# Rebasing the flow-control semaphores of the expert loop (gate/up read, activation transpose, output read) so that each starts from one credit

A Trainium2 kernel in raw Bass, reviewed for correctness before it was run.

## The reference

~~~python
import numpy as np
import jax
import jax.numpy as jnp
from jax import lax
D_MODEL = 1024
BATCH = 1
SEQ = 256
DEPTH = 1
SSM_EXPAND = 1
D_INNER = SSM_EXPAND * D_MODEL
SSM_HEAD_DIM = 64
SSM_HEADS = D_INNER // SSM_HEAD_DIM
SSM_GROUPS = 4
D_STATE = 128
CONV_K = 4
CONV_DIM = D_INNER + 2 * SSM_GROUPS * D_STATE
SSD_CHUNK = 128
DT_MIN = 1e-3
DT_MAX = 1e-1
NSA_HEAD_DIM = 64
NSA_HEADS = D_MODEL // NSA_HEAD_DIM
NSA_GROUPS = 4
NSA_REP = NSA_HEADS // NSA_GROUPS
NSA_WIDTH = NSA_HEADS * NSA_HEAD_DIM
NSA_KV_WIDTH = NSA_GROUPS * NSA_HEAD_DIM
CMP_BLOCK = 32
CMP_STRIDE = 16
CMP_HIDDEN = 2 * NSA_HEAD_DIM
SEL_BLOCK = 64
SEL_TOPN = 8
WINDOW = 256
Q_BLOCK = 64
N_EXPERTS = 32
TOP_K = 4
D_EXPERT = D_MODEL
SWIGLU_ALPHA = 1.702
SWIGLU_LIMIT = 7.0
NORM_EPS = 1e-5
IN_WIDTHS = (
    D_INNER,
    CONV_DIM,
    SSM_HEADS,
    NSA_WIDTH,
    NSA_KV_WIDTH, NSA_KV_WIDTH,
    NSA_KV_WIDTH, NSA_KV_WIDTH,
    NSA_KV_WIDTH, NSA_KV_WIDTH,
    3 * NSA_HEADS,
    2 * D_MODEL,
)
IN_DIM = int(sum(IN_WIDTHS))
IN_OFFSETS = [int(o) for o in np.cumsum(IN_WIDTHS)[:-1]]
kernel_name = 'hybrid_ssd_nsa_moe_block'
def rms_norm(x, w):
    xf = x.astype(jnp.float32)
    y = xf * lax.rsqrt(jnp.mean(xf * xf, axis=-1, keepdims=True) + NORM_EPS)
    return (y * w.astype(jnp.float32)).astype(x.dtype)
def masked_softmax(logits, mask):
    l = jnp.where(mask, logits.astype(jnp.float32), -jnp.inf)
    m = jnp.max(l, axis=-1, keepdims=True)
    m = jnp.where(jnp.isfinite(m), m, 0.0)
    e = jnp.where(mask, jnp.exp(l - m), 0.0)
    return e / jnp.maximum(jnp.sum(e, axis=-1, keepdims=True), 1e-30)
def segsum(a):
    t = a.shape[-1]
    cs = jnp.cumsum(a, axis=-1)
    diff = cs[..., :, None] - cs[..., None, :]
    return jnp.where(jnp.tril(jnp.ones((t, t), dtype=bool)), diff, -jnp.inf)
def ssd_chunked_scan(xh, dt, a, b_mat, c_mat):
    bsz, s, nh, hp = xh.shape
    nc = s // SSD_CHUNK
    def chunk(t):
        return t.reshape((bsz, nc, SSD_CHUNK) + t.shape[2:])
    xc = chunk(xh * dt[..., None])
    bc = chunk(b_mat)
    cc = chunk(c_mat)
    a_dt = jnp.moveaxis(chunk(dt * a), -1, 1)
    a_cs = jnp.cumsum(a_dt, axis=-1)
    decay_in = jnp.exp(segsum(a_dt))
    y_diag = jnp.einsum('bclhn,bcshn,bhcls,bcshp->bclhp', cc, bc, decay_in, xc)
    decay_to_end = jnp.exp(a_cs[..., -1:] - a_cs)
    states = jnp.einsum('bclhn,bhcl,bclhp->bchpn', bc, decay_to_end, xc)
    chunk_decay = jnp.exp(a_cs[..., -1])
    def step(carry, inp):
        st, dec = inp
        return carry * dec[..., None, None] + st, carry
    init = jnp.zeros((bsz, nh, hp, D_STATE), xc.dtype)
    _, prev = lax.scan(step, init, (jnp.moveaxis(states, 1, 0), jnp.moveaxis(chunk_decay, 2, 0)))
    prev = jnp.moveaxis(prev, 0, 1)
    y_off = jnp.einsum('bclhn,bchpn,bhcl->bclhp', cc, prev, jnp.exp(a_cs))
    return (y_diag + y_off).reshape(bsz, s, nh, hp)
def mamba2_mixer(z, xbc, dt_raw, conv_w, conv_b, dt_bias, a_log, d_skip, norm_w):
    bsz, s, _ = xbc.shape
    xbc = lax.conv_general_dilated(
        xbc, conv_w[:, None, :], window_strides=(1,), padding=[(CONV_K - 1, 0)],
        dimension_numbers=('NWC', 'WIO', 'NWC'), feature_group_count=CONV_DIM)
    xbc = jax.nn.silu(xbc + conv_b)
    xs, b_mat, c_mat = jnp.split(xbc, [D_INNER, D_INNER + SSM_GROUPS * D_STATE], axis=-1)
    f32 = jnp.float32
    xh = xs.reshape(bsz, s, SSM_HEADS, SSM_HEAD_DIM).astype(f32)
    rep = SSM_HEADS // SSM_GROUPS
    b_mat = jnp.repeat(b_mat.reshape(bsz, s, SSM_GROUPS, D_STATE), rep, axis=2).astype(f32)
    c_mat = jnp.repeat(c_mat.reshape(bsz, s, SSM_GROUPS, D_STATE), rep, axis=2).astype(f32)
    dt = jax.nn.softplus(dt_raw.astype(f32) + dt_bias.astype(f32))
    a = -jnp.exp(a_log.astype(f32))
    y = ssd_chunked_scan(xh, dt, a, b_mat, c_mat) + d_skip.astype(f32)[:, None] * xh
    y = y.reshape(bsz, s, D_INNER) * jax.nn.silu(z.astype(f32))
    yg = y.reshape(bsz, s, SSM_GROUPS, D_INNER // SSM_GROUPS)
    yg = yg * lax.rsqrt(jnp.mean(yg * yg, axis=-1, keepdims=True) + NORM_EPS)
    return (yg.reshape(bsz, s, D_INNER) * norm_w.astype(f32)).astype(z.dtype)
def compress_blocks(kv, pos, w1, w2):
    bsz, s = kv.shape[:2]
    n_cmp = (s - CMP_BLOCK) // CMP_STRIDE + 1
    idx = np.arange(n_cmp)[:, None] * CMP_STRIDE + np.arange(CMP_BLOCK)[None, :]
    blocks = kv[:, idx] + pos[None, None, :, None, :]
    flat = jnp.moveaxis(blocks, 3, 2).reshape(bsz, n_cmp, NSA_GROUPS, CMP_BLOCK * NSA_HEAD_DIM)
    return jax.nn.gelu(flat @ w1) @ w2
def nsa_mixer(q, k_cmp, v_cmp, k_sel, v_sel, k_win, v_win, gate_logits,
              cmp_pos_k, cmp_w1_k, cmp_w2_k, cmp_pos_v, cmp_w1_v, cmp_w2_v):
    bsz, s, _ = q.shape
    G, R, DH = NSA_GROUPS, NSA_REP, NSA_HEAD_DIM
    q = q.reshape(bsz, s, G, R, DH) * (DH ** -0.5)
    kvshape = (bsz, s, G, DH)
    k_cmp, v_cmp, k_sel, v_sel, k_win, v_win = [
        t.reshape(kvshape) for t in (k_cmp, v_cmp, k_sel, v_sel, k_win, v_win)]
    t_pos = jnp.arange(s)
    kc = compress_blocks(k_cmp, cmp_pos_k, cmp_w1_k, cmp_w2_k)
    vc = compress_blocks(v_cmp, cmp_pos_v, cmp_w1_v, cmp_w2_v)
    n_cmp = kc.shape[1]
    cmp_end = jnp.arange(n_cmp) * CMP_STRIDE + CMP_BLOCK - 1
    cmp_mask = cmp_end[None, :] <= t_pos[:, None]
    p_cmp = masked_softmax(jnp.einsum('bsgrd,bcgd->bgrsc', q, kc), cmp_mask)
    o_cmp = jnp.einsum('bgrsc,bcgd->bsgrd', p_cmp.astype(vc.dtype), vc)
    n_sel = s // SEL_BLOCK
    c_start = np.arange(n_cmp) * CMP_STRIDE
    s_start = np.arange(n_sel) * SEL_BLOCK
    overlap = (c_start[:, None] < s_start[None, :] + SEL_BLOCK) & (c_start[:, None] + CMP_BLOCK > s_start[None, :])
    imp = jnp.einsum('bgrsc,cj->bgsj', p_cmp, jnp.asarray(overlap, p_cmp.dtype))
    cur = t_pos // SEL_BLOCK
    j = jnp.arange(n_sel)[None, :]
    forced = (j == 0) | (j == cur[:, None]) | (j == cur[:, None] - 1)
    valid = j <= cur[:, None]
    imp = jnp.where(forced, jnp.inf, jnp.where(valid, imp, -jnp.inf))
    n_top = min(SEL_TOPN, n_sel)
    _, sel_idx = lax.top_k(imp, n_top)
    ks = jnp.transpose(k_sel.reshape(bsz, n_sel, SEL_BLOCK, G, DH), (0, 3, 1, 2, 4))
    vs = jnp.transpose(v_sel.reshape(bsz, n_sel, SEL_BLOCK, G, DH), (0, 3, 1, 2, 4))
    pad = ((0, 0), (WINDOW, 0), (0, 0), (0, 0))
    kwp = jnp.pad(k_win, pad)
    vwp = jnp.pad(v_win, pad)
    bi = jnp.arange(bsz)[:, None, None, None]
    gi = jnp.arange(G)[None, :, None, None]
    sb_off = jnp.arange(SEL_BLOCK)
    w_off = jnp.arange(Q_BLOCK + WINDOW)
    def query_block(i):
        q0 = i * Q_BLOCK
        qb = lax.dynamic_slice_in_dim(q, q0, Q_BLOCK, axis=1)
        tq = q0 + jnp.arange(Q_BLOCK)
        idx = lax.dynamic_slice_in_dim(sel_idx, q0, Q_BLOCK, axis=2)
        kg = ks[bi, gi, idx].reshape(bsz, G, Q_BLOCK, n_top * SEL_BLOCK, DH)
        vg = vs[bi, gi, idx].reshape(bsz, G, Q_BLOCK, n_top * SEL_BLOCK, DH)
        kpos = (idx[..., None] * SEL_BLOCK + sb_off).reshape(bsz, G, Q_BLOCK, n_top * SEL_BLOCK)
        smask = (kpos <= tq[None, None, :, None])[:, :, None]
        p_sel = masked_softmax(jnp.einsum('bqgrd,bgqmd->bgrqm', qb, kg), smask)
        o_sel = jnp.einsum('bgrqm,bgqmd->bqgrd', p_sel.astype(vg.dtype), vg)
        kw = lax.dynamic_slice_in_dim(kwp, q0, Q_BLOCK + WINDOW, axis=1)
        vw = lax.dynamic_slice_in_dim(vwp, q0, Q_BLOCK + WINDOW, axis=1)
        wpos = q0 - WINDOW + w_off
        wmask = (wpos[None, :] <= tq[:, None]) & (wpos[None, :] > tq[:, None] - WINDOW) & (wpos[None, :] >= 0)
        p_win = masked_softmax(jnp.einsum('bqgrd,bkgd->bgrqk', qb, kw), wmask)
        o_win = jnp.einsum('bgrqk,bkgd->bqgrd', p_win.astype(vw.dtype), vw)
        return o_sel, o_win
    o_sel, o_win = lax.map(query_block, jnp.arange(s // Q_BLOCK))
    o_sel = jnp.moveaxis(o_sel, 0, 1).reshape(bsz, s, G, R, DH)
    o_win = jnp.moveaxis(o_win, 0, 1).reshape(bsz, s, G, R, DH)
    g = jax.nn.sigmoid(gate_logits.reshape(bsz, s, G, R, 3))
    o = g[..., 0, None] * o_cmp + g[..., 1, None] * o_sel + g[..., 2, None] * o_win
    return o.reshape(bsz, s, NSA_WIDTH).astype(q.dtype)
def clamped_swiglu(h):
    x_glu = jnp.minimum(h[..., ::2], SWIGLU_LIMIT)
    x_lin = jnp.clip(h[..., 1::2], -SWIGLU_LIMIT, SWIGLU_LIMIT)
    return x_glu * jax.nn.sigmoid(SWIGLU_ALPHA * x_glu) * (x_lin + 1.0)
def moe_ffn(h, router_w, router_b, w_gate_up, b_gate_up, w_down, b_down):
    bsz, s, d = h.shape
    t = h.reshape(bsz * s, d)
    logits = (t @ router_w + router_b).astype(jnp.float32)
    top_v, top_i = lax.top_k(logits, TOP_K)
    top_w = jax.nn.softmax(top_v, axis=-1)
    combine = jnp.einsum('tk,tke->te', top_w, jax.nn.one_hot(top_i, N_EXPERTS, dtype=jnp.float32)).astype(h.dtype)
    out = jnp.zeros_like(t)
    for e in range(N_EXPERTS):
        a = clamped_swiglu(t @ w_gate_up[e] + b_gate_up[e])
        out = out + combine[:, e:e + 1] * (a @ w_down[e] + b_down[e])
    return out.reshape(bsz, s, d)
def setup_inputs(seed: int = 0) -> dict:
    key = jax.random.key(seed)
    ks = jax.random.split(key, 32)
    f32 = jnp.float32
    L = DEPTH
    def nrm(k, shape, scale):
        return jax.random.normal(k, shape, f32) * scale
    dt = jnp.exp(jax.random.uniform(ks[4], (L, SSM_HEADS), f32) * (np.log(DT_MAX) - np.log(DT_MIN)) + np.log(DT_MIN))
    return {
        'x': nrm(ks[0], (BATCH, SEQ, D_MODEL), 1.0),
        'mix_norm_w': 1.0 + nrm(ks[1], (L, D_MODEL), 0.05),
        'w_in': nrm(ks[2], (L, D_MODEL, IN_DIM), D_MODEL ** -0.5),
        'conv_w': nrm(ks[3], (L, CONV_K, CONV_DIM), CONV_K ** -0.5),
        'conv_b': nrm(ks[5], (L, CONV_DIM), 0.02),
        'dt_bias': dt + jnp.log(-jnp.expm1(-dt)),
        'a_log': jnp.log(jax.random.uniform(ks[6], (L, SSM_HEADS), f32, 1.0, 16.0)),
        'd_skip': 1.0 + nrm(ks[7], (L, SSM_HEADS), 0.05),
        'ssm_norm_w': 1.0 + nrm(ks[8], (L, D_INNER), 0.05),
        'cmp_pos_k': nrm(ks[9], (L, CMP_BLOCK, NSA_HEAD_DIM), 0.1),
        'cmp_w1_k': nrm(ks[10], (L, CMP_BLOCK * NSA_HEAD_DIM, CMP_HIDDEN), (CMP_BLOCK * NSA_HEAD_DIM) ** -0.5),
        'cmp_w2_k': nrm(ks[11], (L, CMP_HIDDEN, NSA_HEAD_DIM), CMP_HIDDEN ** -0.5),
        'cmp_pos_v': nrm(ks[12], (L, CMP_BLOCK, NSA_HEAD_DIM), 0.1),
        'cmp_w1_v': nrm(ks[13], (L, CMP_BLOCK * NSA_HEAD_DIM, CMP_HIDDEN), (CMP_BLOCK * NSA_HEAD_DIM) ** -0.5),
        'cmp_w2_v': nrm(ks[14], (L, CMP_HIDDEN, NSA_HEAD_DIM), CMP_HIDDEN ** -0.5),
        'w_branch_ssm': nrm(ks[15], (L, D_INNER, D_MODEL), D_INNER ** -0.5),
        'w_branch_nsa': nrm(ks[16], (L, NSA_WIDTH, D_MODEL), NSA_WIDTH ** -0.5),
        'w_out': nrm(ks[17], (L, D_MODEL, D_MODEL), D_MODEL ** -0.5),
        'ffn_norm_w': 1.0 + nrm(ks[18], (L, D_MODEL), 0.05),
        'router_w': nrm(ks[19], (L, D_MODEL, N_EXPERTS), D_MODEL ** -0.5),
        'router_b': nrm(ks[20], (L, N_EXPERTS), 0.01),
        'w_gate_up': nrm(ks[21], (L, N_EXPERTS, D_MODEL, 2 * D_EXPERT), D_MODEL ** -0.5),
        'b_gate_up': nrm(ks[22], (L, N_EXPERTS, 2 * D_EXPERT), 0.01),
        'w_down': nrm(ks[23], (L, N_EXPERTS, D_EXPERT, D_MODEL), D_EXPERT ** -0.5),
        'b_down': nrm(ks[24], (L, N_EXPERTS, D_MODEL), 0.01),
        'final_norm_w': 1.0 + nrm(ks[25], (D_MODEL,), 0.05),
    }
def reference(x, mix_norm_w, w_in, conv_w, conv_b, dt_bias, a_log, d_skip, ssm_norm_w,
              cmp_pos_k, cmp_w1_k, cmp_w2_k, cmp_pos_v, cmp_w1_v, cmp_w2_v,
              w_branch_ssm, w_branch_nsa, w_out, ffn_norm_w, router_w, router_b,
              w_gate_up, b_gate_up, w_down, b_down, final_norm_w):
    for l in range(DEPTH):
        h = rms_norm(x, mix_norm_w[l])
        proj = h @ w_in[l]
        (z, xbc, dt_raw, q, k_c, v_c, k_s, v_s, k_w, v_w,
         nsa_gate, merge_gate) = jnp.split(proj, IN_OFFSETS, axis=-1)
        y_ssm = mamba2_mixer(z, xbc, dt_raw, conv_w[l], conv_b[l], dt_bias[l], a_log[l],
                             d_skip[l], ssm_norm_w[l])
        y_nsa = nsa_mixer(q, k_c, v_c, k_s, v_s, k_w, v_w, nsa_gate,
                          cmp_pos_k[l], cmp_w1_k[l], cmp_w2_k[l], cmp_pos_v[l], cmp_w1_v[l], cmp_w2_v[l])
        g_ssm, g_nsa = jnp.split(jax.nn.sigmoid(merge_gate), 2, axis=-1)
        merged = g_ssm * (y_ssm @ w_branch_ssm[l]) + g_nsa * (y_nsa @ w_branch_nsa[l])
        x = x + merged @ w_out[l]
        h = rms_norm(x, ffn_norm_w[l])
        x = x + moe_ffn(h, router_w[l], router_b[l], w_gate_up[l], b_gate_up[l], w_down[l], b_down[l])
    return rms_norm(x, final_norm_w)
_drawn_inputs = setup_inputs
def setup_inputs(seed=0):
    import zlib
    import numpy as np
    out = dict(_drawn_inputs(seed))
    spreads = {}
    factors = {'cmp_pos_k': 13.275, 'b_gate_up': 8.0, 'b_down': 8.0}
    for name, (base, spread) in spreads.items():
        noise = np.random.default_rng([zlib.crc32(name.encode()), seed]).standard_normal(out[name].shape)
        drawn = base * np.exp(spread * noise) if base else spread * noise
        out[name] = jnp.asarray(drawn.astype(out[name].dtype))
    for name, factor in factors.items():
        out[name] = (out[name] * factor).astype(out[name].dtype)
    return out
~~~

## The kernel before

This version passed the check below.

Parts that the change does not touch are left out, as marked.

~~~python
from contextlib import ExitStack
import concourse.bass as bass
from concourse import mybir
F32 = mybir.dt.float32
I32 = mybir.dt.int32
U32 = mybir.dt.uint32
ALU = mybir.AluOpType
ACT = mybir.ActivationFunctionType
AX = mybir.AxisListType
P = 128
D = 1024
SEQ = 256
T = SEQ // P
KT = D // P
HEADS = 16
GROUPS = 4
REP = HEADS // GROUPS
DH = 64
CMP_BLOCK, CMP_STRIDE = 32, 16
NCMP = (SEQ - CMP_BLOCK) // CMP_STRIDE + 1
EXPERTS = 32
TOPK = 4
EPS = 1e-5
NEG = -1e30
CAP = 64
RING = 12
SLOT = 2048
OFF_Z, OFF_XBC, OFF_DT, OFF_Q = 0, 1024, 3072, 3088
OFF_KC, OFF_VC, OFF_KS, OFF_VS, OFF_KW, OFF_VW = 4112, 4368, 4624, 4880, 5136, 5392
OFF_NG, OFF_MG = 5648, 5696
UNITS = ([("xbc", m) for m in range(8)] + [("small", 0), ("kc", 0), ("vc", 0), ("w1k", 0), ("w1v", 0),
# ... lines 32 to 34 left out
NU = len(UNITS)
# ... lines 36 to 104 left out
TOKENS = token_order()
def hybrid_block(nc, x, mix_norm_w, w_in, conv_w, conv_b, dt_bias, a_log, d_skip, ssm_norm_w,
# ... lines 107 to 109 left out
    with ExitStack() as ctx:
        def sb(name, shape, dt=F32):
            return ctx.enter_context(nc.sbuf_tensor(name, shape, dt))
        def sem(name):
            return ctx.enter_context(nc.semaphore(name))
# ... lines 115 to 128 left out
        X = sb("X", [P, T, D])
        HT = sb("HT", [P, KT, SEQ])
        XC = sb("XC", [P, 16, SEQ])
        YV = sb("YV", [P, 8, SEQ])
        ZS = sb("ZS", [P, 8, SEQ])
        XDT = sb("XDT", [P, 3 * D])
        ST = sb("ST", [P, D])
        E = sb("E", [P, 2, 512])
        GM = sb("GM", [P, 2, P])
        EC = sb("EC", [P, 2, 512])
        CTE = sb("CTE", [P, 2, 512])
        TH = sb("TH", [P, 2, 512])
        QT = sb("QT", [P, 8, SEQ])
        KD = sb("KD", [P, 2, GROUPS, SEQ])
        VT = sb("VT", [P, 2, T, 256])
        PR = sb("PR", [P, P])
        PC = sb("PC", [P, P])
        PH = sb("PH", [P, 96])
        IDN = sb("IDN", [P, P])
        UPP = sb("UPP", [P, P])
        UST = sb("UST", [P, P])
        ONE = sb("ONE", [P, P])
        CM = sb("CM", [P, 256])
        CMC = sb("CMC", [P, T, 16])
        IOI = sb("IOI", [P, P], I32)
        IOT = sb("IOT", [P, P])
        EIO = sb("EIO", [P, EXPERTS])
        TH3 = sb("TH3", [P, 3])
        HM = sb("HM", [P, 8])
        W2K = sb("W2K", [P, 2, DH])
        W2V = sb("W2V", [P, DH])
        DTB = sb("DTB", [P, HEADS])
        ALG = sb("ALG", [P, HEADS])
        DCOL = sb("DCOL", [P, 8])
        RB = sb("RB", [P, EXPERTS])
        SM = sb("SM", [P, T, 64])
        DT = sb("DT", [P, 8, T, HEADS])
        ADT = sb("ADT", [P, T, HEADS])
        CS = sb("CS", [P, T, HEADS])
        DE = sb("DE", [P, HEADS])
        NG = sb("NG", [P, T, 48])
        ss = sb("ss", [P, 8])
        HID = sb("HID", [P, 2, GROUPS, 16])
        BDK = sb("BDK", [P, GROUPS, 2, 16])
        AMX = sb("AMX", [P, 2, 4, 4])
        VBD = part(ST, 0, 2, 8, DH)
        PCS = part(E, 0, T, HEADS, 16)
        PCT = part(E, 512, T, 2, P)
        BTK = part(ZS, 0, GROUPS, P)
        HIDT = part(EC, 0, 2, 5, 64)
        CST = part(GM, 0, 6, T, HEADS)
        RW_ = part(GM, 0, KT, EXPERTS)
        HVR = part(CTE, 0, 2, 2, REP, 16)
        KC2 = part(ZS, 0, GROUPS, SEQ)
        VC2 = part(ZS, 1024, GROUPS, SEQ)
        HN = part(ZS, 0, T, D)
        OT = part(ZS, 0, 8, SEQ)
        GA = part(XC, 0, T, 2048)
        SQ = EC
        SP = part(XDT, 0, 2, 2, 2, 256)
        PTS = part(XDT, 2048, 2, 512)
        MG = part(QT, 0, T, D)
        H2 = part(XC, 0, T, D)
        H2T = part(XC, 2048, KT, SEQ)
        WFF = part(YV, 0, D)
        WFN = part(YV, 1024, D)
        BGU = part(KD, 0, 2048)
        BDN = part(VT, 0, D)
        XTS = part(ZS, 0, KT, 2, CAP)
        SGA = part(ZS, 1024, 512)
        GBU = part(ZS, 1536, 512)
        LBU = part(HT, 0, 512)
        ABU = part(HT, 512, 512)
        ATS = part(HT, 1024, 4, P)
        YSB = part(HT, 1536, 512)
        CTS = part(QT, 0, 2, T, P)
        SPR = part(QT, 512, T, 2, CAP)
        CPR = part(QT, 768, T, 2, P)
        OHE = part(QT, 1280, 2, CAP)
        C2 = part(QT, 1408, 2, T, 2)
        SLT = part(QT, 1424, T, EXPERTS)
        CW = part(QT, 1488, T, EXPERTS)
        MSK = part(QT, 1552, T, EXPERTS)
        LG = part(QT, 1616, T, EXPERTS)
        MX8 = part(QT, 1680, T, 8)
        CWT = part(QT, 1712, T, P)
        OH4 = part(XDT, 0, T, TOPK, EXPERTS)
        OW4 = part(XDT, 256, T, TOPK, EXPERTS)
        RT = part(XDT, 512, 16, T, 8)
        RJ = part(XDT, 1024, T, D)
        IX8 = sb("IX8", [P, T, 8], U32)
        RCI = sb("RCI", [P, 1], I32)
        psum = ctx.enter_context(nc.psum_tensor("psum", [P, 8, 512], F32))
# ... lines 222 to 224 left out
        (x_in, rows_in, small_in, late_in, const_done, dve_own, act_own, pool_own, hn_ready, ht_full,
# ... lines 226 to 232 left out
         sq_root, h2_ready, h2t_full, h2t_act, h2t_dve, rt_full, lg_ready, mx_ready, te_ready, msk_ready,
         rk_full, slot_ready, round_ready, acc_ready, cwt_full, bd_full, final_in, norm_ready, stored,
         prep_done, xte_full, xte_ready, gu_read, ct_full, ct_ready, y_ready, o_full, o_read, g_ready,
         sig_ready, act_ready, at_full, at_ready, zero_ready) = [sem(n) for n in (
            "x_in rows_in small_in late_in const_done dve_own act_own pool_own hn_ready ht_full "
            "ht_act ht_dve par_full par_ready hv_done th_ready th_used xd_done sm_ready dt_e dt_w "
# ... lines 239 to 244 left out
            "sq_root h2_ready h2t_full h2t_act h2t_dve rt_full lg_ready mx_ready te_ready msk_ready "
            "rk_full slot_ready round_ready acc_ready cwt_full bd_full final_in norm_ready stored "
            "prep_done xte_full xte_ready gu_read ct_full ct_ready y_ready o_full o_read g_ready "
            "sig_ready act_ready at_full at_ready zero_ready").split()]
        loads = {u: 2 if UNITS[u][0] == "small" else 1 for u in range(NU)}
        full_at, slot_total = {}, [0] * RING
# ... lines 251 to 292 left out
        def _(sp):
# ... lines 294 to 326 left out
            with sp.Fori(1, r * EXPERTS) as n:
                expert(n % EXPERTS, n)
            sp.wait_ge(norm_ready, 1)
            sp.dma_start(out[0].rearrange("(t p) d -> p t d", p=P), RJ).then_inc(stored, 16)
            sp.wait_ge(stored, 16)
        @block.gpsimd
        def _(pool):
# ... lines 334 to 345 left out
            own.settle()
            pool.sem_inc(const_done, 1)
            own.mark(g.affine_select(out=UPP[:], in_=UPP[:], pattern=[[1, P]], compare_op=ALU.is_ge,
                                     fill=0.0, base=0, channel_multiplier=-1))
# ... lines 350 to 373 left out
            own.settle()
            pool.sem_inc(const_done, 1)
            for kind, k in TOKENS:
                if kind == "XD":
# ... lines 378 to 383 left out
                    own.settle()
                    pool.sem_inc(xd_done, 1)
                elif kind == "XT" and k < 2:
                    if k == 0:
# ... lines 388 to 416 left out
            own.settle()
            pool.sem_inc(zero_ready, 1)
        @block.tensor
        def _(pe):
# ... lines 421 to 636 left out
                        for y in range(2):
                            for bl in range(t + 1):
                                last = y == 1 and bl == t
                                ins = mm(psum[64 * hh:64 * hh + 64, 7, 0:P],
                                         VT[:, y, bl, DH * (j // 2):DH * (j // 2) + DH],
                                         PTS[:, hh, P * (y * (t + 1) + bl):P * (y * (t + 1) + bl) + P],
                                         start=False, stop=last, skip_group_check=True)
                    ins.then_inc(pv_full, 1)
                elif kind == "MT":
                    pe.wait_ge(mg_ready, k + 1)
                    if k >= 2:
                        pe.wait_ge(mt_ready, k - 1)
                    for kk in range(2):
                        for t in range(T):
                            ins = tr(bank(3 + k % 2, 2, T, P)[:, kk, t],
                                     MG[:, t, P * (2 * k + kk):P * (2 * k + kk) + P])
                    ins.then_inc(mt_full, 1)
            pe.wait_ge(h2_ready, 2)
            for b in range(4):
                for kk in range(2):
                    for t in range(T):
                        ins = tr(bank(3 + b, 2, T, P)[:, kk, t], H2[:, t, P * (2 * b + kk):P * (2 * b + kk + 1)])
                ins.then_inc(h2t_full, 1)
            pe.wait_ge(h2t_act, 2)
            pe.wait_ge(h2t_dve, 2)
            pe.wait_ge(late_in, 16 * 5)
            for t in range(T):
                for k in range(KT):
                    ins = mm(bank(7, EXPERTS, off=EXPERTS * t), H2T[:, k, P * t:P * t + P], RW_[:, k, :],
                             start=(k == 0), stop=(k == KT - 1))
            ins.then_inc(rt_full, 1)
            pe.wait_ge(msk_ready, 1)
            mm(bank(3, EXPERTS), UST[:], MSK[:, 0], start=True, stop=True)
            mm(bank(3, EXPERTS, off=32), ONE[:], MSK[:, 0], start=True, stop=False)
            mm(bank(3, EXPERTS, off=32), UST[:], MSK[:, 1], start=False, stop=True)
            mm(bank(3, EXPERTS, off=64), ONE[:], MSK[:, 0], start=True, stop=False)
            mm(bank(3, EXPERTS, off=64), ONE[:], MSK[:, 1], start=False, stop=True).then_inc(rk_full, 1)
            for t in range(T):
                ins = tr(bank(4, T, P)[0:EXPERTS, t], CW[:, t])
            ins.then_inc(cwt_full, 1)
            pe.wait_ge(late_in, 16 * 5)
            pe.wait_ge(cwt_full, 2)
            for t in range(T):
                for h in range(2):
                    ins = mm(psum[:, 5 + h, :], CWT[0:EXPERTS, t], BDN[0:EXPERTS, 512 * h:512 * h + 512],
                             start=True, stop=True)
                ins.then_inc(bd_full, 1)
                pe.wait_ge(acc_ready, t + 1)
            def gather():
                for k in range(KT):
                    for t in range(T):
                        ins = mm(bank(5 + k // 4, P, off=P * (k % 4)), H2[:, t, P * k:P * k + P],
                                 SPR[:, t].rearrange("p a b -> p (a b)"), start=(t == 0), stop=(t == T - 1))
                ins.then_inc(xte_full, 1)
            def combine(n, s):
                for t in range(T):
                    pe.wait_ge(o_read, 2 * n + t)
                    for h in range(2):
                        r = slice(64 * h, 64 * h + 64)
                        ins = mm(psum[:, 3 + h, :], CTS[r, 1 - s, t], YSB[r, :], start=True, stop=True)
                    ins.then_inc(o_full, 1)
            pe.wait_ge(prep_done, 1)
            gather()
            pe.wait_ge(zero_ready, 1)
            r = rounds(pe)
            with pe.Fori(0, r * EX2) as i:
                for s in range(2):
                    n = i * 2 + s
                    if s == 0:
                        pe.wait_ge(xte_ready, i + 1)
                        pe.wait_ge(prep_done, i + 1)
                    pe.wait_ge(gu_read, n)
                    for c in range(4):
                        mm(psum[64 * (c % 2):64 * (c % 2) + 64, c // 2, :], OHE[0:EXPERTS, s],
                           BGU[0:EXPERTS, 512 * c:512 * c + 512], start=True, stop=False)
                    for k in range(KT):
                        slot = (NU + k) % RING
                        pe.wait_ge(ring_full[slot], n * 16 + (slot_total[slot] + 16))
                        for c in range(4):
                            ins = mm(psum[64 * (c % 2):64 * (c % 2) + 64, c // 2, :], XTS[:, k, s],
                                     ring[:, slot, 512 * c:512 * c + 512], start=False, stop=(k == KT - 1))
                        ins.then_inc(unit_done, 1)
                    pe.wait_ge(at_ready, n)
                    for t in range(T):
                        ins = tr(bank(7, T, P)[:, t], CPR[:, t, s])
                    ins.then_inc(ct_full, 1)
                    pe.wait_ge(y_ready, n + 1)
                    combine(n, s)
                    pe.wait_ge(act_ready, n + 1)
                    pe.wait_ge(ct_ready, n + 1)
                    for jb in range(4):
                        ins = tr(bank(7, 4, P)[:, jb], ABU[:, P * jb:P * jb + P])
                    ins.then_inc(at_full, 1)
                    if s == 1:
                        pe.wait_ge(prep_done, i + 2)
                        gather()
                    pe.wait_ge(at_ready, n + 1)
                    for k in range(KT):
                        slot = (NU + 8 + k // 2) % RING
                        if k % 2 == 0:
                            pe.wait_ge(ring_full[slot], n * 16 + (slot_total[slot] + 16))
                        q, hf = k // 4, (k // 2) % 2
                        lhs = ATS[:, 2 * q + k % 2, 64 * hf:64 * hf + 64]
                        for h in range(2):
                            ins = mm(psum[64 * h:64 * h + 64, 2, :], lhs,
                                     ring[:, slot, 1024 * (k % 2) + 512 * h:1024 * (k % 2) + 512 * h + 512],
                                     start=(k == 0), stop=(k == KT - 1))
                        if k % 2:
                            ins.then_inc(unit_done, 1)
            pe.wait_ge(y_ready, r * EXPERTS + 1)
            pe.wait_ge(ct_ready, r * EXPERTS)
            combine(r * EXPERTS, 0)
        @block.scalar
        def _(act):
            own = Own(act, act_own)
            a = nc.scalar.activation
            rows = [(mix_norm_w, 8), (ssm_norm_w, 8), (conv_b, 16), (conv_w, 64), (cmp_pos_k, 16),
                    (cmp_pos_v, 16)]
            at = 0
            for w, nrow in rows:
                flat = w[0] if len(w.shape) == 2 else w[0].rearrange("a b -> (a b)")
                act.dma_start(PR[at:at + nrow, :], flat.rearrange("(a b) -> a b", b=P)).then_inc(rows_in, 16)
                at += nrow
            act.dma_start(DTB[:], dt_bias[0].partition_broadcast(P)).then_inc(small_in, 16)
            act.dma_start(ALG[:], a_log[0].partition_broadcast(P)).then_inc(small_in, 16)
            dcol = d_skip[0].rearrange("(j two) -> two j", two=2)
            for hh in range(2):
                act.dma_start(DCOL[64 * hh:64 * hh + 64, :], dcol[hh].partition_broadcast(64),
                              allow_slow_non_contiguous=True).then_inc(small_in, 16)
            act.dma_start(W2K[:, 0], cmp_w2_k[0]).then_inc(small_in, 16)
            act.dma_start(W2K[:, 1], cmp_w2_k[0]).then_inc(small_in, 16)
            act.dma_start(W2V[:], cmp_w2_v[0]).then_inc(small_in, 16)
            act.dma_start(RB[:], router_b[0].partition_broadcast(P)).then_inc(small_in, 16)
            act.wait_ge(x_in, 16)
            for t in range(T):
                a(part(YV, D * t, D), X[:, t], ACT.Square, accum_out=ss[:, t:t + 1]).then_inc(ss_ready, 1)
            act.wait_ge(dve_own, 1)
            a(ss[:, 2:4], ss[:, 0:2], ACT.Sqrt).then_inc(sq_root, 1)
            act.wait_ge(par_ready, 1)
            for b in (0, 2):
                act.wait_ge(ht_full, b + 1)
                for kk in range(2):
                    ins = a(HT[:, 2 * b + kk], bank(b, 2, SEQ)[:, kk], ACT.Copy,
                            scale=PC[:, 2 * b + kk:2 * b + kk + 1])
                ins.then_inc(ht_act, 1)
            act.wait_ge(ht_dve, 2)
            n_th = 0
            for kind, k in TOKENS:
                if kind == "P":
                    what, m = UNITS[k]
                    if what in ("w1k", "w1v", "small", "vs", "bs", "bn", "wo"):
                        continue
                    b = bank_of[k]
# ... lines 790 to 857 left out
                    if k >= 4:
                        if k >= 6:
                            act.wait_ge(cte_done, k - 5)
                        a(EC[:, k % 2], psum[:, 3], ACT.Exp).then_inc(ecs_done, 1)
                elif kind == "GY":
                    act.wait_ge(gy_ready, k + 1)
                    if k == 0:
                        act.wait_ge(cte_done, 4)
                    if k >= 2:
                        act.wait_ge(gn_full, k - 1)
                    a(SQ[:, k % 2], YV[:, 2 * k:2 * k + 2].rearrange("p a b -> p (a b)"), ACT.Square
                      ).then_inc(sq_ready, 1)
                elif kind == "GN":
                    act.wait_ge(gn_full, k + 1)
                    own.mark(a(CTE[:, k % 2, 0:SEQ], bank(6, SEQ), ACT.Ln, scale=0.25 / 256, bias=ss[:, 6:7]))
                    own.settle()
                    a(CTE[:, k % 2, SEQ:2 * SEQ], CTE[:, k % 2, 0:SEQ], ACT.Exp, scale=-0.5).then_inc(rb_ready, 1)
                elif kind == "CS":
                    act.wait_ge(cs_sub, 1)
                    a(PCS[:], PCS[:], ACT.Exp).then_inc(cs_exp, 1)
                elif kind == "CP":
                    act.wait_ge(cp_full, 1)
                    a(PCT[:], bank(5, T, 2, P), ACT.Copy).then_inc(cp_read, 1)
                elif kind == "SC":
                    b, nk = k % 2, P * (k // 8 + 1)
                    act.wait_ge(nm_ready, k + 1)
                    for hh in range(2):
                        for y in range(2):
                            q = 2 * hh + y
                            ins = a(SP[:, b, hh, y, 0:nk], SP[:, b, hh, y, 0:nk], ACT.Exp,
                                    bias=AMX[:, b, 1, q:q + 1], accum_out=AMX[:, b, 2, q:q + 1])
                    ins.then_inc(ex_done, 1)
                elif kind == "PT":
                    n = 2 * P * (k // 8 + 1)
                    act.wait_ge(pt_full, k + 1)
                    if k >= 1:
                        act.wait_ge(pv_full, k)
                    a(PTS[:, 0, 0:n], psum[:, 5, 0:n], ACT.Copy).then_inc(pt_act, 1)
                elif kind == "PV":
                    t, j = k // 8, k % 8
                    act.wait_ge(pv_full, k + 1)
                    a(OT[:, j, P * t:P * t + P], bank(7, P), ACT.Copy).then_inc(pv_read, 1)
                elif kind == "MT":
                    act.wait_ge(mt_full, k + 1)
                    a(HT[:, 2 * k:2 * k + 2].rearrange("p a b -> p (a b)"), psum[:, 3 + k % 2], ACT.Copy,
                      scale=0.5).then_inc(mt_ready, 1)
            act.wait_ge(mg_ready, 4)
            act.wait_ge(unit_done, NU - 4)
            act.dma_start(RW_, router_w[0].rearrange("(k p) e -> p k e", p=P)).then_inc(late_in, 16)
            act.dma_start(WFF, ffn_norm_w[0].partition_broadcast(P)).then_inc(late_in, 16)
            act.dma_start(WFN, final_norm_w.partition_broadcast(P)).then_inc(late_in, 16)
            act.dma_start(BGU[0:EXPERTS, :], b_gate_up[0]).then_inc(late_in, 16)
            act.dma_start(BDN[0:EXPERTS, :], b_down[0]).then_inc(late_in, 16)
            act.wait_ge(x2_ready, 4)
            for t in range(T):
                a(RJ[:, t], X[:, t], ACT.Square, accum_out=ss[:, t:t + 1]).then_inc(ss_ready, 1)
            act.wait_ge(norm_ready, 0)
            act.wait_ge(lg_ready, 1)
            a(ss[:, 2:4], ss[:, 0:2], ACT.Sqrt).then_inc(sq_root, 1)
            for b in (0, 2):
                act.wait_ge(h2t_full, b + 1)
                a(H2T[:, 2 * b:2 * b + 2].rearrange("p a b -> p (a b)"), psum[:, 3 + b], ACT.Copy
                  ).then_inc(h2t_act, 1)
            act.wait_ge(mx_ready, 1)
            for t in range(T):
                ins = a(RT[:, 2, t, 0:TOPK], MX8[:, t, 0:TOPK], ACT.Exp, bias=RT[:, 1, t, 0:1],
                        accum_out=RT[:, 3, t, 0:1])
            ins.then_inc(te_ready, 1)
            def tokens_in():
                for b in range(2):
                    ins = a(XTS[:, 4 * b:4 * b + 4].rearrange("p a b c -> p (a b c)"), psum[:, 5 + b], ACT.Copy)
                ins.then_inc(xte_ready, 1)
            act.wait_ge(xte_full, 1)
            tokens_in()
            act.wait_ge(zero_ready, 1)
            act.sem_inc(y_ready, 1)
            r = rounds(act)
            with act.Fori(0, r * EX2) as i:
                for s in range(2):
                    n = i * 2 + s
                    act.wait_ge(ct_full, n + 1)
                    a(CTS[:, s], bank(7, T, P), ACT.Copy).then_inc(ct_ready, 1)
                    act.wait_ge(g_ready, n + 1)
                    a(SGA, GBU, ACT.Sigmoid, scale=1.702).then_inc(sig_ready, 1)
                    act.wait_ge(at_full, n + 1)
                    a(ATS.rearrange("p a b -> p (a b)"), psum[:, 7], ACT.Copy).then_inc(at_ready, 1)
                    if s == 1:
                        act.wait_ge(xte_full, i + 2)
                        tokens_in()
                    act.wait_ge(unit_done, n * RING + (NU + RING))
                    a(YSB, psum[:, 2], ACT.Copy).then_inc(y_ready, 1)
            act.wait_ge(final_in, 1)
            for t in range(T):
                a(RJ[:, t], X[:, t], ACT.Square, accum_out=ss[:, t:t + 1]).then_inc(ss_ready, 1)
            act.wait_ge(lg_ready, 3)
            a(ss[:, 2:4], ss[:, 0:2], ACT.Sqrt).then_inc(sq_root, 1)
        @block.vector
        def _(dve):
            own = Own(dve, dve_own)
            v = nc.vector
            def inv_rms(n, done):
                dve.wait_ge(ss_ready, 2 * n)
                done(v.tensor_scalar(ss[:, 0:2], ss[:, 0:2], 1.0 / D, EPS, ALU.mult, ALU.add))
                dve.wait_ge(sq_root, n)
                own.mark(v.reciprocal(ss[:, 4:6], ss[:, 2:4]))
                own.settle()
            inv_rms(1, own.mark)
            for t in range(T):
                v.tensor_scalar(HN[:, t], X[:, t], ss[:, 4 + t:5 + t], None, ALU.mult).then_inc(hn_ready, 1)
            own.mark(v.memset(ss[:, 6:7], EPS))
            dve.wait_ge(par_full, 1)
            own.mark(v.tensor_copy(PC[:], bank(4, P)))
            own.settle()
            own.mark(v.tensor_scalar(PH[:, 0:80], PC[:, 16:96], 0.5, None, ALU.mult))
            own.mark(v.tensor_scalar(PH[:, 80:88], PC[:, 8:16], 0.5, None, ALU.mult))
            own.settle()
            dve.sem_inc(par_ready, 1)
            for b in (1, 3):
                dve.wait_ge(ht_full, b + 1)
                for kk in range(2):
                    ins = v.tensor_scalar(HT[:, 2 * b + kk], bank(b, 2, SEQ)[:, kk],
                                          PC[:, 2 * b + kk:2 * b + kk + 1], None, ALU.mult)
                ins.then_inc(ht_dve, 1)
            n_th = 0
            for kind, k in TOKENS:
                if kind == "P":
                    what, m = UNITS[k]
                    if what in ("w1k", "w1v", "kc", "vc", "ks", "kw", "vw", "q", "mg"):
                        continue
                    b = bank_of[k]
                    pv = bank(b, 2, SEQ)
                    dve.wait_ge(unit_done, k + 1)
                    if what == "xbc":
# ... lines 991 to 1009 left out
                    elif what == "z":
# ... lines 1011 to 1014 left out
                        own.settle()
                        dve.sem_inc(proj_free[b], 1)
                        dve.sem_inc(th_used, 1)
                        n_th += 1
                    elif what == "bs":
# ... lines 1020 to 1029 left out
                    elif what == "wo":
                        xo = X[:, :, 256 * m:256 * m + 256]
                        v.tensor_tensor(xo, xo, pv, ALU.add).then_inc(x2_ready, 1)
                        dve.wait_ge(x2_ready, m + 1)
                        dve.sem_inc(proj_free[b], 1)
                elif kind == "F":
                    dve.wait_ge(th_ready, n_th + 1)
# ... lines 1037 to 1070 left out
                elif kind == "S1":
# ... lines 1072 to 1075 left out
                    own.settle()
                    dve.sem_inc(cs_ready, 1)
                elif kind == "XT":
                    c, half = k // 2, k % 2
# ... lines 1080 to 1101 left out
                elif kind == "K2":
# ... lines 1103 to 1108 left out
                    own.settle()
                    dve.sem_inc(k2_ready, 1)
                elif kind == "V2":
                    dve.wait_ge(y_full, 8)
# ... lines 1113 to 1116 left out
                    own.settle()
                    dve.sem_inc(hvr_ready, 1)
                    dve.wait_ge(v2_full, 1)
                    for hb in range(2):
# ... lines 1121 to 1123 left out
                    own.settle()
                    dve.sem_inc(v2_ready, 1)
                elif kind == "A":
                    c, gr, b = k // 4, k % 4, k % 2
# ... lines 1128 to 1153 left out
                elif kind == "GN":
# ... lines 1155 to 1164 left out
                    own.settle()
                    dve.sem_inc(yn_ready, 1)
                elif kind == "CS":
                    dve.wait_ge(cs_full, 1)
# ... lines 1169 to 1258 left out
            for t in range(T):
                own.mark(v.tensor_scalar(RT[:, 5, t, 0:TOPK], RT[:, 2, t, 0:TOPK], RT[:, 4, t, 0:1], None, ALU.mult))
            own.settle()
            for t in range(T):
                own.mark(v.tensor_tensor(OW4[:, t], OH4[:, t], RT[:, 5, t, 0:TOPK].unsqueeze(2)
                                         .to_broadcast([P, TOPK, EXPERTS]), ALU.mult))
            own.settle()
            for t in range(T):
                own.mark(v.tensor_reduce(CW[:, t], OW4[:, t].rearrange("p q e -> p e q"), AX.X, ALU.add))
            own.settle()
            dve.sem_inc(msk_ready, 1)
            dve.wait_ge(rk_full, 1)
            own.mark(v.tensor_scalar(MSK, MSK, -1e4, 1e4, ALU.mult, ALU.add))
            own.mark(v.tensor_reduce(RT[:, 6, 0, 0:1], bank(3, EXPERTS, off=64), AX.X, ALU.max))
            own.settle()
            own.mark(v.tensor_tensor(SLT, bank(3, T, EXPERTS), MSK, ALU.add))
            own.mark(v.tensor_scalar(RT[:, 7, 0, 0:3], TH3[:], RT[:, 6, 0, 0:1], None, ALU.is_lt))
            own.settle()
            own.mark(v.tensor_reduce(RT[:, 8, 0, 0:1], RT[:, 7, 0, 0:3], AX.X, ALU.add))
            own.settle()
            own.mark(v.tensor_scalar(RCI[:], RT[:, 8, 0, 0:1], 1.0, None, ALU.add))
            own.settle()
            dve.sem_inc(round_ready, 1)
            dve.sem_inc(slot_ready, 1)
            dve.wait_ge(cwt_full, 1)
            own.mark(v.tensor_copy(CWT[0:EXPERTS], bank(4, T, P)[0:EXPERTS]))
            own.settle()
            dve.sem_inc(cwt_full, 1)
            for t in range(T):
                dve.wait_ge(bd_full, t + 1)
                xo = X[:, t].rearrange("p (a b) -> p a b", a=2)
                v.tensor_tensor(xo, xo, psum[:, 5:7, :], ALU.add).then_inc(acc_ready, 1)
            dve.wait_ge(acc_ready, T)
            def prepare(e0, settled, base):
                cols = bass.ds(e0, 2)
                def go(k, ins):
                    ins.then_inc(dve_own, 1)
                    return ins
                v.tensor_copy(C2[:, 0], SLT[:, :, cols]).then_inc(dve_own, 1)
                v.tensor_copy(C2[:, 1], CW[:, :, cols]).then_inc(dve_own, 1)
                v.tensor_copy(OHE[0:EXPERTS], IDN[0:EXPERTS, cols].unsqueeze(2)
                              .to_broadcast([EXPERTS, 2, CAP])).then_inc(dve_own, 1)
                dve.wait_ge(dve_own, base + 3)
                v.tensor_scalar(SLT[:, :, cols], SLT[:, :, cols], float(-CAP), None, ALU.add).then_inc(dve_own, 1)
                for t in range(T):
                    for s in range(2):
                        v.tensor_scalar(SPR[:, t, s], IOT[:, 0:CAP], C2[:, 0, t, s:s + 1], None, ALU.is_equal
                                        ).then_inc(dve_own, 1)
                        v.tensor_scalar(CPR[:, t, s], IOT[:], C2[:, 0, t, s:s + 1], C2[:, 1, t, s:s + 1],
                                        ALU.is_equal, ALU.mult).then_inc(dve_own, 1)
                dve.wait_ge(dve_own, base + 12)
                dve.sem_inc(prep_done, 1)
            PREP = 12
            prepare(0, None, own.n)
            base = own.n + PREP
            per = PREP + 2
            r = rounds(dve)
            with dve.Fori(0, r * EX2) as i:
                for s in range(2):
                    n = i * 2 + s
                    dve.wait_ge(unit_done, n * RING + (NU + 8))
                    gu = psum[:, 0:2, :].rearrange("p q (f two) -> p q f two", two=2)
                    v.tensor_scalar(GBU.rearrange("p (q f) -> p q f", q=2), gu[:, :, :, 0], 7.0, None, ALU.min
                                    ).then_inc(g_ready, 1)
                    v.tensor_scalar(LBU.rearrange("p (q f) -> p q f", q=2), gu[:, :, :, 1], 7.0, -7.0,
                                    ALU.min, ALU.max).then_inc(gu_read, 1)
                    dve.wait_ge(sig_ready, n + 1)
                    v.tensor_tensor(GBU, GBU, SGA, ALU.mult).then_inc(dve_own, 1)
                    dve.wait_ge(dve_own, i * per + (base + (1 if s == 0 else 2)))
                    dve.wait_ge(gu_read, n + 1)
                    v.scalar_tensor_tensor(out=ABU, in0=LBU, scalar=1.0, in1=GBU, op0=ALU.add, op1=ALU.mult
                                           ).then_inc(act_ready, 1)
                    for t in range(T):
                        dve.wait_ge(o_full, n * 2 + (t + 1))
                        xo = X[:, t].rearrange("p (a b) -> p a b", a=2)
                        v.tensor_tensor(xo, xo, psum[:, 3:5, :], ALU.add).then_inc(o_read, 1)
                    if s == 1:
                        dve.wait_ge(ct_full, n + 1)
                        prepare(((i + 1) % EX2) * 2, None, i * per + (base + 2))
            nexp = r * EXPERTS
            for t in range(T):
                dve.wait_ge(o_full, nexp * 2 + (t + 1))
                xo = X[:, t].rearrange("p (a b) -> p a b", a=2)
                v.tensor_tensor(xo, xo, psum[:, 3:5, :], ALU.add).then_inc(o_read, 1)
            dve.wait_ge(o_read, nexp * 2 + 2)
            dve.sem_inc(final_in, 1)
            dve.wait_ge(ss_ready, 6)
            v.tensor_scalar(ss[:, 0:2], ss[:, 0:2], 1.0 / D, EPS, ALU.mult, ALU.add).then_inc(lg_ready, 2)
            dve.wait_ge(sq_root, 3)
            v.reciprocal(ss[:, 4:6], ss[:, 2:4]).then_inc(lg_ready, 1)
            dve.wait_ge(lg_ready, 4)
            for t in range(T):
                v.scalar_tensor_tensor(out=RJ[:, t], in0=X[:, t], scalar=ss[:, 4 + t:5 + t], in1=WFN,
                                       op0=ALU.mult, op1=ALU.mult).then_inc(lg_ready, 1)
            dve.wait_ge(lg_ready, 6)
            dve.sem_inc(norm_ready, 1)
_INS = ['x', 'mix_norm_w', 'w_in', 'conv_w', 'conv_b', 'dt_bias', 'a_log', 'd_skip', 'ssm_norm_w',
        'cmp_pos_k', 'cmp_w1_k', 'cmp_w2_k', 'cmp_pos_v', 'cmp_w1_v', 'cmp_w2_v', 'w_branch_ssm',
        'w_branch_nsa', 'w_out', 'ffn_norm_w', 'router_w', 'router_b', 'w_gate_up', 'b_gate_up', 'w_down',
        'b_down', 'final_norm_w']
def kernel(**inputs):
    import numpy as _np
    import concourse.bacc as _bacc
    from concourse import mybir as _mybir
    from concourse.bass_utils import run_bass_kernel_spmd as _run
    nc = _bacc.Bacc("TRN2", target_bir_lowering=False, num_devices=1)
    arrays, args = {}, []
    for name in _INS:
        a = _np.ascontiguousarray(inputs[name])
        arrays[f"in_{name}_dram"] = a
        args.append(nc.dram_tensor(f"in_{name}_dram", a.shape, _mybir.dt.from_np(a.dtype), kind="ExternalInput").ap())
    args.append(nc.dram_tensor("out_0_dram", (1, 256, 1024), _mybir.dt.float32, kind="ExternalOutput").ap())
    hybrid_block(nc, *args)
    r = _run(nc, [arrays], core_ids=[0])
    return r.results[0]["out_0_dram"]
~~~

## The change

In the looped expert phase, TensorE waits on `gu_read`, `at_ready` and `o_read` before it reuses PSUM banks, and in the first trip the first wait on each asked for zero. The change gives each of the three semaphores one increment before the loop, from the engine that also raises it inside the loop. Every wait on them goes up by one, so each wait names a real increment and the spacing between producer and consumer stays the same. A wait on `norm_ready` for zero, which could never block, is dropped.

~~~diff
--- before.py
+++ after.py
@@ -689,9 +689,9 @@
                                  SPR[:, t].rearrange("p a b -> p (a b)"), start=(t == 0), stop=(t == T - 1))
                 ins.then_inc(xte_full, 1)
             def combine(n, s):
                 for t in range(T):
-                    pe.wait_ge(o_read, 2 * n + t)
+                    pe.wait_ge(o_read, n * 2 + (t + 1))
                     for h in range(2):
                         r = slice(64 * h, 64 * h + 64)
                         ins = mm(psum[:, 3 + h, :], CTS[r, 1 - s, t], YSB[r, :], start=True, stop=True)
                     ins.then_inc(o_full, 1)
@@ -704,9 +704,9 @@
                     n = i * 2 + s
                     if s == 0:
                         pe.wait_ge(xte_ready, i + 1)
                         pe.wait_ge(prep_done, i + 1)
-                    pe.wait_ge(gu_read, n)
+                    pe.wait_ge(gu_read, n + 1)
                     for c in range(4):
                         mm(psum[64 * (c % 2):64 * (c % 2) + 64, c // 2, :], OHE[0:EXPERTS, s],
                            BGU[0:EXPERTS, 512 * c:512 * c + 512], start=True, stop=False)
                     for k in range(KT):
@@ -715,9 +715,9 @@
                         for c in range(4):
                             ins = mm(psum[64 * (c % 2):64 * (c % 2) + 64, c // 2, :], XTS[:, k, s],
                                      ring[:, slot, 512 * c:512 * c + 512], start=False, stop=(k == KT - 1))
                         ins.then_inc(unit_done, 1)
-                    pe.wait_ge(at_ready, n)
+                    pe.wait_ge(at_ready, n + 1)
                     for t in range(T):
                         ins = tr(bank(7, T, P)[:, t], CPR[:, t, s])
                     ins.then_inc(ct_full, 1)
                     pe.wait_ge(y_ready, n + 1)
@@ -729,9 +729,9 @@
                     ins.then_inc(at_full, 1)
                     if s == 1:
                         pe.wait_ge(prep_done, i + 2)
                         gather()
-                    pe.wait_ge(at_ready, n + 1)
+                    pe.wait_ge(at_ready, n + 2)
                     for k in range(KT):
                         slot = (NU + 8 + k // 2) % RING
                         if k % 2 == 0:
                             pe.wait_ge(ring_full[slot], n * 16 + (slot_total[slot] + 16))
@@ -910,9 +910,8 @@
             act.dma_start(BDN[0:EXPERTS, :], b_down[0]).then_inc(late_in, 16)
             act.wait_ge(x2_ready, 4)
             for t in range(T):
                 a(RJ[:, t], X[:, t], ACT.Square, accum_out=ss[:, t:t + 1]).then_inc(ss_ready, 1)
-            act.wait_ge(norm_ready, 0)
             act.wait_ge(lg_ready, 1)
             a(ss[:, 2:4], ss[:, 0:2], ACT.Sqrt).then_inc(sq_root, 1)
             for b in (0, 2):
                 act.wait_ge(h2t_full, b + 1)
@@ -930,8 +929,9 @@
             act.wait_ge(xte_full, 1)
             tokens_in()
             act.wait_ge(zero_ready, 1)
             act.sem_inc(y_ready, 1)
+            act.sem_inc(at_ready, 1)
             r = rounds(act)
             with act.Fori(0, r * EX2) as i:
                 for s in range(2):
                     n = i * 2 + s
@@ -1311,8 +1311,10 @@
             PREP = 12
             prepare(0, None, own.n)
             base = own.n + PREP
             per = PREP + 2
+            dve.sem_inc(gu_read, 1)
+            dve.sem_inc(o_read, 1)
             r = rounds(dve)
             with dve.Fori(0, r * EX2) as i:
                 for s in range(2):
                     n = i * 2 + s
@@ -1324,9 +1326,9 @@
                                     ALU.min, ALU.max).then_inc(gu_read, 1)
                     dve.wait_ge(sig_ready, n + 1)
                     v.tensor_tensor(GBU, GBU, SGA, ALU.mult).then_inc(dve_own, 1)
                     dve.wait_ge(dve_own, i * per + (base + (1 if s == 0 else 2)))
-                    dve.wait_ge(gu_read, n + 1)
+                    dve.wait_ge(gu_read, n + 2)
                     v.scalar_tensor_tensor(out=ABU, in0=LBU, scalar=1.0, in1=GBU, op0=ALU.add, op1=ALU.mult
                                            ).then_inc(act_ready, 1)
                     for t in range(T):
                         dve.wait_ge(o_full, n * 2 + (t + 1))
@@ -1339,9 +1341,9 @@
             for t in range(T):
                 dve.wait_ge(o_full, nexp * 2 + (t + 1))
                 xo = X[:, t].rearrange("p (a b) -> p a b", a=2)
                 v.tensor_tensor(xo, xo, psum[:, 3:5, :], ALU.add).then_inc(o_read, 1)
-            dve.wait_ge(o_read, nexp * 2 + 2)
+            dve.wait_ge(o_read, nexp * 2 + 3)
             dve.sem_inc(final_in, 1)
             dve.wait_ge(ss_ready, 6)
             v.tensor_scalar(ss[:, 0:2], ss[:, 0:2], 1.0 / D, EPS, ALU.mult, ALU.add).then_inc(lg_ready, 2)
             dve.wait_ge(sq_root, 3)
~~~

## The check

The check is the build for the chip, then a run in the instruction-level simulator with its race detector on. The run must end, and the outputs must be finite and agree with the reference within bounds. The ways it can end:

A. it passes
B. a data race: two accesses to the same memory (SBUF, PSUM or DRAM) that nothing orders, a PSUM bank conflict among them
C. a semaphore race: a wait that different increments can meet, or an increment or clear that is not ordered with a wait and can change what the wait sees
D. deadlock or hang: instructions wait on each other for ever, whether the build finds the cycle, the simulator stops, or the run times out
E. NaN or inf turns up in an output or on the way
F. wrong values: finite, but they differ from the reference by more than the check allows
G. a read of memory that was never written or still holds another tile's data, or an access out of bounds
H. the build refuses the kernel: no space, an operand or instruction that the hardware rules do not allow, or a check of the builder such as low-precision accumulation
I. the chip stops the program with an error

## The review, before the run

The change touches only synchronisation, so the main question is whether every wait moved by exactly the new initial credit. Below, n is the expert trip and N = `r * EXPERTS`.

**`gu_read` (PSUM banks 0 and 1).**
- The credit is `dve.sem_inc(gu_read, 1)`, after `prepare(0, None, own.n)`. The `LBU` instruction adds one per trip, so trips 0..n-1 leave n+1.
- TensorE waits for n+1 before its `start=True` bias matmuls, so the previous gate/up read is finished.
- VectorE's wait before `ABU` is n+2, which includes this trip's `LBU`. Leaving it at n+1 would have dropped the read-after-write order on `LBU`.
- `GBU` completes before `LBU` starts to matter: ScalarE waits on `g_ready` and VectorE on `sig_ready`.

**`at_ready` (bank 7 and `ATS`).**
- ScalarE gives one credit beside `act.sem_inc(y_ready, 1)`, then one per trip after copying bank 7 into `ATS`.
- The `CPR` transposes wait for n+1, meaning the `ATS` copy of trip n-1 is done.
- The down matmuls wait for n+2, meaning this trip's copy is done. Both waits were moved.
- Between the two uses of bank 7, `ct_ready >= n + 1` is unchanged and has no credit.

**`o_read` (banks 3 and 4, and X).**
- There is one credit, then two increments per trip.
- `combine(n, s)` waits for `n * 2 + (t + 1)`. In trip 0, t=0 needs 1 (the credit) and t=1 needs 2 (VectorE's add for t=0). In trip 1, t=0 needs 3, which is 1+2.
- After the loop the value is 2N+1. The last `combine(r * EXPERTS, 0)` needs 2N+1 and then 2N+2.
- The final VectorE adds bring it to 2N+3, and `dve.wait_ge(o_read, nexp * 2 + 3)` asks exactly that. It still covers the last add before `final_in`.

**Deadlock.** VectorE gives its two credits right after `prep_done`, with no new wait. TensorE's first `gather()` already needed that `prep_done`. ScalarE gives its credit after `tokens_in()` and `zero_ready`, and neither depends on the loop. No credit waits for the TensorE instruction that needs it.

**Semaphore races.**
- Each of the three is raised by one engine only. The plain `sem_inc` runs on the sequencer while later increments come at instruction completion, so they could only overlap if a loop increment could arrive early.
- It cannot. The first `LBU` needs `unit_done` from matmuls behind TensorE's wait for 1. The first `o_read` add needs `o_full`, issued after the wait for 1. The first `ATS` copy needs `at_full`, likewise behind the wait.

**VectorE's own count.** The credits do not touch `dve_own`, so `base = own.n + PREP` and `per = PREP + 2` remain right.

**Data reuse.** The PSUM edges are the former ones, with a stronger first trip. `YSB` and `CTS` for the first dummy combine still rest on `zero_ready` and the `y_ready` credit. X is added in the same chain through `o_full` and `o_read`.

**The dropped wait.** `act.wait_ge(norm_ready, 0)` was always true. The `Sqrt` after it is still held by `lg_ready >= 1`.

**Build.** Consecutive `sem_inc` calls already occur (`proj_free` then `th_used`). The expression forms `n * 2 + (t + 1)` and `n + 2` match forms used elsewhere. No operand, shape or buffer changes, so numerics and initialisation stay as in the passing version.

The place that deserves the least trust is the `o_read` tail, where loop, final combine and final wait must agree; the numbers above do agree. A use of one of these three semaphores in the lines left out would be the remaining risk, but each one's producer and consumer sides are complete in the code shown.

Chances: A 95%, B 1%, C 1.5%, D 1.5%, E 0%, F 0.5%, G 0%, H 0.5%, I 0%.

Forecast: A

## The result

The version passed the check.

## Which parts matter

Each of these was run through the same check:

- the change without its part at lines 693 to 693 (from `pe.wait_ge(o_read, 2 * n + t)`) of the kernel before: failed with a data race ("PsumBankConflict: PSUM bank conflict (core 0): DVE READ(psum) and the earlier PE WRITE(psum) both use PSUM bank 3, partitions 0-31, and nothing orders them: the earlier instruction is PE instruction #1303 and engine DVE is only synchronized with PE instructions through #1302. Two engines may not access one 2048-byte PSUM bank within the same 32-partition quadrant at the same time, reads included and whether or not their bytes overlap (here partitions 0-127 on PE and 0-127 on DVE): the bank is one single-ported RAM per partition and the hardware does not ")
- the change without its part at lines 708 to 719 (from `pe.wait_ge(gu_read, n)`) of the kernel before: passed the check
- the change without its part at lines 1328 to 1343 (from `dve.wait_ge(gu_read, n + 1)`) of the kernel before: failed with a data race ("RaceCondition: Single-core race (core 0) / READ(X) without proper synchronization with prior op WRITE(X) which is DVE instruction #845, but this READ is only synchronized with DVE instructions through #844. / Prior Instruction I-3604 : DVE TensorTensor wait:S[o_full]>=R[DVE_tmp_3601] out=[dt.float32@X_set+1024:[[2048, 128], [1, 1024]]] in=[dt.float32@X_set+1024:[[2048, 128], [1, 1024]], dt.float32@psum_set+1536:[[4096, 128], [1, 1024]]] op=AluOpType.add  update:S[o_read]++1")

## Why

Three semaphores now carry one increment that no data stands behind. A wait protects what it protected before only if its target rose by the same one.

**`o_read`, banks 3 and 4.** Before `combine(n, s)` writes for step t, the credit plus 2n + t finished adds give 2n + t + 1. That is the target of `pe.wait_ge(o_read, n * 2 + (t + 1))`, so every earlier read of the two banks is complete.

The run with the old `2 * n + t` and the credit kept shows the slip. TensorE then gets one step ahead, because the credit stands in for an add that is still to come. With n = 0 and t = 1 the wait asks for 1, which the credit alone supplies. The simulator reported a PSUM bank conflict on bank 3: the VectorE read is ordered only through PE #1302, while PE #1303 also writes the bank. This part is needed.

**`o_read`, the tail.** With N = `r * EXPERTS`, the loop leaves 2N + 1 and the two last adds bring 2N + 3. `dve.wait_ge(o_read, nexp * 2 + 3)` therefore covers both adds before `final_in`.

With `nexp * 2 + 2` the wait is met after the t = 0 add. The run without lines 1328 to 1343 reported a READ(X) not ordered after a write to `X_set+1024`, the t = 1 half of X, by an add that updates `o_read`. This fits the tail exactly. The message does not name the reading engine. By the code it is most likely ScalarE's `Square`, which waits on `final_in`.

**`gu_read` before `ABU`.** The same left-out part also put this wait back to `n + 1`, which the credit and n earlier `LBU` instructions already satisfy. The report named X and not `LBU`.

A second order exists. The `GBU` multiply follows `LBU` on VectorE, and `dve.wait_ge(dve_own, ...)` waits for that multiply. The race messages word synchronisation as "through" an instruction number, which suggests that waiting for a later VectorE instruction covers earlier ones. Whether this half matters alone was not run.

**`gu_read` and `at_ready` at the top of the trip.** The run that kept both credits but put both waits back to `n` passed. The code shows why these waits are not the only order:
- In trip n-1 TensorE waited for `act_ready` at n. That is `ABU` of trip n-1, which needed both the `GBU` and the `LBU` results, so the reads of banks 0 and 1 were over.
- In trip n-1 TensorE also waited for `at_ready` at n + 1, through `pe.wait_ge(at_ready, n + 2)`. That is already the new target of the wait before the `CPR` transposes.

Raising these two waits keeps the numbering uniform but carries no order that the check needs.

**`at_ready` before the down matmuls.** One credit and n + 1 copies make n + 2, so this trip's `ATS` copy is done. At `n + 1` the credit would let TensorE read `ATS` while ScalarE writes it, and nothing else in the lines shown orders the two. Not run.

**The credits.** TensorE's trip 0 waits for `gu_read` at 1 before its bias matmuls. The first `LBU` comes later in the chain, behind `unit_done` from those same trips' matmuls. Without the credit TensorE would wait for VectorE and VectorE for TensorE. Not run.

**The dropped wait.** `act.wait_ge(norm_ready, 0)` asks for a value that a counter starting at zero always has.

The runs do not settle which credit is needed on its own, or whether the top-of-trip waits do any work besides uniform numbering.

## On a chip

No chip run is shown. A PSUM overlap that the simulator stops would not stop on a chip: the PSUM page of the Trainium skill says a collision lets the run finish with an error status and mostly wrong data for the reader, so the `o_read` targets in `combine` matter there just as much. The `LBU` read has a `GBU` multiply between it and its writer besides the `gu_read` wait; by the VectorE page of the Trainium skill one intervening VectorE instruction removed the stale reads measured there.

## The review in hindsight

The forecast was right. The deciding step was counting `o_read` through to the end: "After the loop the value is 2N+1", then 2N+2 and 2N+3. Both left-out runs that failed point at that semaphore, and the review named its tail as the place of least trust.

One sentence was probably too strong: "Leaving it at n+1 would have dropped the read-after-write order on `LBU`." It took `gu_read` as the only order there. The line just above, `dve.wait_ge(dve_own, i * per + (base + (1 if s == 0 else 2)))`, waits for a multiply issued after `LBU`, and the run without that part was reported for X instead.

The review likewise gave the top-of-trip `gu_read` and `at_ready` waits as what protects banks 0, 1 and 7. It did not note that the previous trip's `act_ready` and `at_ready` waits already imply them. The run that put both back passed. Neither point touched the forecast, since with the credits in place the extra order closes no cycle here.

## What to carry to other kernels

When a semaphore gets an initial credit that is not meant to change the spacing, list every wait on it, the one after the loop included, and raise each by the credit. One wait left behind can let its engine run a step early, as the bank 3 conflict and the early `final_in` show. For each wait also ask whether another semaphore already implies it: a pass with such a wait left low shows at most that the wait was redundant there, not that the count was right.
